# A change to a kernel

A Trainium2 kernel in Tile. Each change is traced through the code before it is run; then its result is given, and at the end why.

## The inputs

From the reference program:

~~~python
D_MODEL = 1024
BATCH = 1
SEQ = 1024
DEPTH = 1
N_MIXERS = 2
EPS = 1e-6
ATT_Q_HEADS = 16
ATT_KV_HEADS = 4
ATT_GROUP = ATT_Q_HEADS // ATT_KV_HEADS
ATT_HEAD_DIM = 64
WINDOW = 128
ATT_BLOCK = 128
REL_BUCKETS = 32
REL_MAX_DIST = 128
RET_HEADS = 4
RET_QK_DIM = D_MODEL // RET_HEADS
RET_V_DIM = 2 * RET_QK_DIM
RET_CHUNK = 128
ROPE_BASE = 10000.0
FFN_HIDDEN = -(-8 * D_MODEL // (3 * 256)) * 256
CHUNK = 64
N_MOD = 6
M_HEADS = 4
M_QK_DIM = 128
M_V_DIM = 256
M_QK_WIDTH = M_HEADS * M_QK_DIM
M_V_WIDTH = M_HEADS * M_V_DIM
CONV_WIDTH = 4
A_HEADS = 8
Q_LORA = 384
KV_LORA = 256
QK_NOPE = 128
QK_ROPE = 64
V_HEAD = 128
A_V_WIDTH = A_HEADS * V_HEAD
ROPE_THETA = 10000.0
Q_BLOCK = 128
N_BRANCHES = 2
IN_SIZES = (M_QK_WIDTH, M_QK_WIDTH, M_V_WIDTH, M_V_WIDTH, M_HEADS, M_HEADS,
            Q_LORA, KV_LORA, QK_ROPE, N_BRANCHES * D_MODEL)
D_IN = sum(IN_SIZES)
IN_SPLIT_POINTS = tuple(sum(IN_SIZES[:i + 1]) for i in range(len(IN_SIZES) - 1))
N_GROUPS = 4
def setup_inputs(seed=0):
    out = dict(first_inputs(seed))
    for name, value in second_inputs(seed + 1).items():
        if name != "x":
            out[name + "_2"] = value
    return out
def setup_inputs(seed=0):
    import zlib
    import numpy as np
    out = dict(_drawn_inputs(seed))
    spreads = {}
    factors = {'att_sink': 64.0,
     'mix_norm_pre': 3.931,
     'mix_norm_post': 2.864,
     'ffn_norm_pre': 2.675,
     'ffn_norm_post': 3.423,
     'mod_b_2': 3.458,
     'norm1_g_2': 8.0,
     'conv_b_2': 8.0,
     'igate_b_2': 64.0,
     'fgate_b_2': 7.545,
     'q_norm_g_2': 8.0,
     'kv_norm_g_2': 8.0,
     'w_uq_2': 3.751,
     'norm2_g_2': 5.39,
     'b_group_2': 7.762,
     'b_router_2': 8.0,
     'final_norm_g_2': 7.517}
    for name, (base, spread) in spreads.items():
        noise = np.random.default_rng([zlib.crc32(name.encode()), seed]).standard_normal(out[name].shape)
        drawn = base * np.exp(spread * noise) if base else spread * noise
        out[name] = __import__('jax').numpy.asarray(drawn.astype(out[name].dtype))
    for name, factor in factors.items():
        out[name] = (out[name] * factor).astype(out[name].dtype)
    return out
~~~

## The kernel

This version passes the check below. Parts that the changes do not touch are left out, as marked.

~~~python
import math
from contextlib import ExitStack
import numpy as np
import concourse.bass as bass
import concourse.tile as tile
from concourse import mybir
from concourse._compat import with_exitstack
F32 = mybir.dt.float32
F32R = mybir.dt.float32r
I32 = mybir.dt.int32
AF = mybir.ActivationFunctionType
OP = mybir.AluOpType
PSUM = bass.MemoryType.PSUM
DRAM = bass.MemoryType.DRAM
S = 1024
D = 1024
NT = 8
# ... lines 18 to 22 left out
def row_bcast(src, n, parts=128, offset=0):
    return bass.AP(tensor=src.tensor, offset=src.offset + offset, ap=[[0, parts], [1, n]])
class Kernel:
# ... lines 26 to 29 left out
        self.const = self.ctx.enter_context(self.tc.tile_pool(name="const", bufs=1))
        c = self.const
        self.ident = c.tile([128, 128], F32, name="ident")
        nc.gpsimd.memset(self.ident, 1.0)
        nc.gpsimd.affine_select(self.ident, self.ident, pattern=[[1, 128]], compare_op=OP.is_equal,
                                fill=0.0, base=0, channel_multiplier=-1)
        self.dram = self.ctx.enter_context(self.tc.tile_pool(name="dram", bufs=1, space=DRAM))
    def pools(self):
        tc, ctx = self.tc, self.ctx
        self.big = ctx.enter_context(tc.tile_pool(name="big", bufs=1))
        self.TL = self.region(3, "TL", F32R)
        self.Y = self.region(1, "Y")
        self.small = ctx.enter_context(tc.tile_pool(name="small", bufs=3))
        self.wp = ctx.enter_context(tc.tile_pool(name="wp", bufs=1))
        self.raw_bufs, self.hl_bufs = 3, 3
        self.k2p = ctx.enter_context(tc.tile_pool(name="k2p", bufs=1))
        self.ps = ctx.enter_context(tc.tile_pool(name="ps", bufs=1, space=PSUM))
    def k4(self, shape, name, dt=F32):
        return self.arena.tile(shape, dt, name=name, tag="k4", bufs=self.k4_bufs)
# ... lines 49 to 52 left out
    def k2(self, shape, name, dt=F32):
        return self.k2p.tile(shape, dt, name=name, tag="k2", bufs=4)
    def h2(self, shape, name, dt=F32):
        return self.arena.tile(shape, dt, name=name, tag="h2", bufs=8)
    def vx(self, shape, name, dt=F32):
        return self.arena.tile(shape, dt, name=name, tag="vx", bufs=4)
    def region(self, r, name, dt=F32):
        return self.big.tile([128, 8, S], dt, name=name, tag=f"R{r}")
    def pmm(self, shape=(128, 512)):
        return self.ps.tile(list(shape), F32, name="mm", tag="mm", bufs=3)
    def ptp(self, shape=(128, 512)):
        return self.ps.tile(list(shape), F32, name="pt", tag="tp", bufs=2)
    def pss(self, shape=(128, 512)):
        return self.ps.tile(list(shape), F32, name="pss", tag="s", bufs=3)
    def pany(self, shape=(128, 512)):
        self.flip = not getattr(self, "flip", False)
        return self.pmm(shape) if self.flip else self.pss(shape)
    def sm(self, name, n):
        return self.small.tile([128, 4], F32, name=name)[:, 0:n]
    def rstd(self, ss, n, scale):
        nc = self.nc
        ms = self.sm("ms", n)
        nc.vector.tensor_scalar(ms, ss, scale, EPS, op0=OP.mult, op1=OP.add)
        y = self.sm("rs", n)
        nc.vector.tensor_scalar(y.bitcast(I32), ms.bitcast(I32), -0.5, 1597463007.0, op0=OP.mult, op1=OP.add)
        t = self.sm("rt", n)
        u = self.sm("ru", n)
        def msyy():
            if n == 1:
                nc.vector.scalar_tensor_tensor(t, y, ms, y, op0=OP.mult, op1=OP.mult)
            else:
                nc.vector.tensor_tensor(t, y, ms, op=OP.mult)
                nc.vector.tensor_tensor(t, t, y, op=OP.mult)
        msyy()
        nc.vector.tensor_scalar(u, t, 0.375, -1.25, op0=OP.mult, op1=OP.add)
        nc.vector.tensor_tensor(u, u, t, op=OP.mult)
        nc.vector.scalar_tensor_tensor(y, u, 1.875, y, op0=OP.add, op1=OP.mult)
        msyy()
        nc.vector.tensor_scalar(t, t, -0.5, 1.5, op0=OP.mult, op1=OP.add)
        nc.vector.tensor_tensor(y, y, t, op=OP.mult)
        return y
    def silu_col(self, cvec, name):
        nc = self.nc
        r = self.k2([8, 128], "crow")
        nc.sync.dma_start(r, cvec.rearrange("o (k p) -> (o k) p", p=128))
        ps = self.ptp()
        nc.tensor.transpose(ps[:, 0:8], r, self.ident[0:8, 0:8])
        out = self.const.tile([128, 8], F32, name=name)
        nc.scalar.activation(out, ps[:, 0:8], AF.Silu)
        return out
    def mod_rows(self, w, j, ccol, out, offset):
        nc = self.nc
        ps = self.pss()
# ... lines 106 to 113 left out
        pt = self.ptp((128, 2, 128))
# ... lines 115 to 118 left out
    def sumsq(self, src, junk):
        nc = self.nc
        ss = self.sm("ss", 1)
        nc.scalar.activation(junk, src, AF.Square, accum_out=ss)
        return ss
    def split(self, h, l, src, engine=None):
        self.nc.scalar.activation(h, src, AF.Copy)
        (engine or self.nc.vector).tensor_tensor(l, src, f32(h), op=OP.subtract)
    def half_to_T(self, half, B):
        nc = self.nc
        for k in range(8):
            ps = self.ptp()
            for i in range(4):
                nc.tensor.transpose(ps[:, i * 128:(i + 1) * 128],
                                    self.Y[:, half * 4 + i, k * 128:(k + 1) * 128], self.ident)
            s = slice(half * 512, half * 512 + 512)
            nc.scalar.activation(self.TH[:, k, s], ps, AF.Identity, bias=B[:, k:k + 1])
            nc.vector.scalar_tensor_tensor(self.TL[:, k, s], ps, B[:, k:k + 1], f32(self.TH[:, k, s]),
                                           op0=OP.add, op1=OP.subtract)
    def raw_unit(self, src, shape=(2, 512)):
        nc = self.nc
        raw = self.wp.tile([128, 1024], F32, name="raw", bufs=self.raw_bufs)
        if not isinstance(src, list):
            src = [src]
        n0 = 0
        raw_v = raw if shape is None else raw[:, :shape[0] * shape[1]].rearrange("p (a b) -> p a b", a=shape[0])
        for s in src:
            if len(src) == 1:
                nc.sync.dma_start(raw_v, s)
            else:
                w = s.shape[-1]
                nc.sync.dma_start(raw_v[:, :, n0:n0 + w], s)
                n0 += w
        return raw
    def wunit(self, src, shape=None, k4=False, dst=None, raw=None):
        n = 1024 if shape is None else shape[0] * shape[1]
        raw = (self.raw_unit(src, shape) if raw is None else raw)[:, :n]
        if dst is not None:
            h, l = dst
        elif k4:
            h, l = self.k4([128, 1024], "uh", F32R), self.k4([128, 1024], "ul", F32R)
        else:
            h = self.wp.tile([128, 1024], F32R, name="wh", bufs=self.hl_bufs)
            l = self.wp.tile([128, 1024], F32R, name="wl", bufs=self.hl_bufs)
        h, l = h[:, :n], l[:, :n]
        self.split(h, l, raw)
        if shape is not None:
            h = h.rearrange("p (a b) -> p a b", a=shape[0])
            l = l.rearrange("p (a b) -> p a b", a=shape[0])
        return h, l
    def mm3(self, ps, triples):
        nc = self.nc
        n = len(triples)
        for i, (ah, al, bh, bl) in enumerate(triples):
            nc.tensor.matmul(ps, ah, bh, start=i == 0, stop=False)
            nc.tensor.matmul(ps, ah, bl, start=False, stop=False)
            nc.tensor.matmul(ps, al, bh, start=False, stop=i == n - 1)
# ... lines 176 to 184 left out
    def all_mods(self, *groups):
        for g in groups:
            yield from self.mod_steps(*g)
    def mod_steps(self, m, cc, vectors, late=0, wl=False):
# ... lines 189 to 193 left out
                raw = self.wp.tile([128, 1024], F32, name="raw", bufs=self.raw_bufs)
# ... lines 195 to 220 left out
        ps = self.ptp()
# ... lines 222 to 225 left out
    def block1_attention(self):
        nc, tc, a = self.nc, self.tc, self.a
        TL, Y = self.TL, self.Y
        ada_w, ada_b = a["ada_w"], a["ada_b"]
        x = a["x"]
        with ExitStack() as ctx:
            at = self.const
            wq = a["att_w_qkv"]
            def wcols(c0, n):
                return wq[0, :, c0:c0 + n].rearrange("(k p) m -> p k m", p=128)
# ... lines 236 to 313 left out
            def project(g, kvu, order, QW=None):
                KH, KL = self.k4([128, S], "KH", F32R), self.k4([128, S], "KL", F32R)
                V = self.arena.tile([128, NT, 64], F32, name="V", tag="v", bufs=2)
                Q = [[None] * 4 for _ in range(2)]
                G[g] = (KH, KL, V, Q)
                for u, half in order:
# ... lines 320 to 324 left out
                    if u is None:
# ... lines 326 to 331 left out
                        if QW is None:
                            QW = q_units(g)
# ... lines 334 to 400 left out
            G = {}
            self.r, self.suffix = {}, {"ada": "", "mod": "_2"}
            mods = self.mod_steps("ada", self.cc, (("G1", 2, (0.0, "mix_norm_post")), ("A2", 4, (1.0, "ffn_norm_pre")),
                                                   ("B2", 3, None)))
# ... lines 405 to 440 left out
    def wo_unit(self, nh, k, dst=None, raw=None):
        return self.wunit(self.wo_src(nh, k), (2, 512), dst=dst, raw=raw)
    def out_proj(self, i, nh, units):
        TH, TL = self.TH, self.TL
        s = slice(i * 128, i * 128 + 128)
        ps = self.pmm()
# ... lines 447 to 449 left out
    def out_proj_first(self):
        units = [self.wo_unit(0, k) for k in range(0, 6, 2)]
        units.append(self.wo_unit(0, 6, [self.k4([128, D], n, F32R) for n in ("uh", "ul")]))
# ... lines 453 to 459 left out
    def residual_norm(self, i, G, A, xin, xout, xt):
# ... lines 461 to 463 left out
        G, A = view(G), view(A)
# ... lines 465 to 474 left out
        nc.vector.scalar_tensor_tensor(Yi, xt, r, A, op0=OP.mult, op1=OP.mult)
        yield
    def xt_slot(self, i, last=False):
        if last:
            raw, t4 = i % 5 > 2, self.k4 if i % 5 == 2 else self.vx
        else:
            raw, t4 = i % 2, self.k4
        t = self.wp.tile([128, D], F32, name="xt", tag="raw", bufs=self.raw_bufs) if raw else t4([128, D], "xt")
        return t.rearrange("p (a b) -> p a b", a=2)
    def norms(self, make):
        live = []
        for i in range(NT):
            live.append(make(i))
            for t in live[:-4:-1]:
                next(t, None)
            yield
        for t in live[:-3:-1]:
            next(t)
        yield
        next(live[-1])
        yield
    def bcast(self, row, name):
# ... lines 497 to 503 stand in the diff
        T3h, T3l = two(self.vx, "t3h"), two(self.vx, "t3l")
        T2h, T2l, T4h, T4l = [two(self.k4, n) for n in ("t2h", "t2l", "t4h", "t4l")]
        a, b = slice(0, 512), slice(512, 1024)
        cut = lambda t: [t[k // 2][:, k % 2] for k in range(4)]
        self.T = T = {"00": ([TH[:, k, a] for k in range(4)], [TL[:, k, a] for k in range(4)]),
                      "10": ([TH[:, 4 + k, a] for k in range(4)], [TL[:, 4 + k, a] for k in range(4)]),
                      "11": ([TH[:, 4 + k, b] for k in range(4)], [TL[:, 4 + k, b] for k in range(4)]),
                      "t1": ([TH[:, k, b] for k in range(4)], [TL[:, k, b] for k in range(4)]),
# ... lines 512 to 516 left out
        def low(n, k, t):
            self.split(T[n][0][k], T[n][1][k], t)
        for k in range(4):
            B0, B1 = B[:, k:k + 1], B[:, 4 + k:5 + k]
            t1, t3 = self.k2([128, 512], "t1"), self.k2([128, 512], "t3")
            t2, t4 = self.h2([128, 512], "t2"), self.h2([128, 512], "t4")
# ... lines 523 to 528 stand in the diff
            nc.scalar.activation(h, p11, AF.Identity, bias=B1)
            V.scalar_tensor_tensor(t2, p11, B1, t1, op0=OP.add, op1=OP.subtract)
            low("t1", k, t1)
            V.tensor_tensor(t3, t2, x00, op=OP.subtract)
            low("t3", k, t3)
            V.scalar_tensor_tensor(t4, p10, B1, t2, op0=OP.add, op1=OP.subtract)
            low("t2", k, t2)
# ... lines 536 to 538 left out
    def left_sums(self, raw, w, s):
        V = self.nc.vector
        a0, a1 = raw[0][:, 0:512], raw[0][:, 512:1024]
        b0, b1 = raw[1][:, 0:512], raw[1][:, 512:1024]
        self.split(w[0], w[1], b1)
        V.tensor_tensor(b1, b0, b1, op=OP.add)
        yield
        V.tensor_tensor(b0, a0, b0, op=OP.subtract)
        V.tensor_tensor(a0, b1, a0, op=OP.subtract)
        yield
        self.split(s[2], s[3], raw[1])
        yield
        V.tensor_tensor(a1, a1, a0, op=OP.subtract)
        self.split(s[0], s[1], raw[0])
        yield
    def left_parts(self, w):
        cut = lambda h, l, n: ([h[:, n * 512 + k * 128:n * 512 + k * 128 + 128] for k in range(4)],
                               [l[:, n * 512 + k * 128:n * 512 + k * 128 + 128] for k in range(4)])
        parts = {"a11": cut(w[0], w[1], 0), "a12": cut(w[0], w[1], 1)}
        if len(w) > 2:
            parts.update(a22=cut(w[2], w[3], 0), s2=cut(w[4], w[5], 0), s4=cut(w[4], w[5], 1),
                         s3=cut(w[6], w[7], 0), s1=cut(w[6], w[7], 1))
        return parts
    def product(self, ps, a, b):
        nc = self.nc
        for k in range(4):
            (ah, al), (bh, bl) = (a[0][k], a[1][k]), (b[0][k], b[1][k])
# ... lines 566 to 571 stand in the diff
        TH, TL, Y = self.TH, self.TL, self.Y
        w_in, w_out = a["ffn_w_in"], a["ffn_w_out"]
        NH = 22
        G1, A2 = self.bcast(self.r["G1"], "G1"), self.bcast(self.r["A2"], "A2")
        B2 = self.load_cols(self.const, self.r["B2"], "B2")
        x1 = self.dram.tile([S, D], F32, name="x1")
        units = [self.wo_unit(1, 0, [self.k4([128, D], n, F32R) for n in ("uh", "ul")], self.wo_raw[0]),
# ... lines 579 to 581 left out
        rows = lambda i: slice(i * 128, i * 128 + 128)
        norms = self.norms(lambda i: self.residual_norm(i, G1, A2, a["x"][0, rows(i), :], x1[rows(i), :],
                                                        self.xt_slot(i)))
        for i in range(NT):
            self.out_proj(i, 1, units)
            next(norms)
            if i == 6:
# ... lines 589 to 715 stand in the diff
        def unit(j, dst):
            U[j] = dst
            self.split(*dst, self.raw_unit(w_out[0, j * 128:(j + 1) * 128, :], None))
        for j in range(5, 8):
            unit(j, wpt())
        OH, OL = self.region(2, "OH", F32R), self.region(3, "OL", F32R)
        for j in range(5):
            unit(j, (OH[:, j], OL[:, j]))
        Y = self.Y = self.region(1, "Y")
# ... lines 725 to 735 left out
        for at, (c, i) in enumerate(todo):
# ... lines 737 to 740 left out
            if (c, i) == (1, 7):
                G2, A3 = self.bcast(self.r["G2"], "G2"), self.bcast(self.r["A3"], "A3")
                B3 = self.load_cols(self.const, self.r["B3"], "B3")
# ... lines 744 to 771 left out
            if c < 2:
                for _ in range(2):
                    next(mods, None)
            else:
                if i == 0:
                    TH, TL = self.TH, self.TL = self.region(2, "TH", F32R), self.region(3, "TL", F32R)
                    norms = self.norms(lambda i: self.residual_norm(
                        i, G2, A3, x1[rows(i), :], self.x2[rows(i), :], self.xt_slot(i, True)))
# ... lines 780 to 795 stand in the diff
        out = []
        nk = self.a[w].shape[1] // 128
        for u, k in enumerate(range(0, nk, per)):
            m = min(per, nk - k)
            src = self.a[w][0, k * 128:(k + m) * 128, c0:c0 + n].rearrange("(k p) m -> p k m", p=128)
            h, l = self.wunit(src, (m, n), k4=u >= k4_from,
                              dst=None if dst is None else (dst[:, 2 * u], dst[:, 2 * u + 1]))
            out += [(h[:, j], l[:, j]) for j in range(m)]
        return out
    def token_rows(self, ps, i, units):
        s = slice(i * 128, i * 128 + 128)
        self.mm3(ps, [(self.TH[:, k, s], self.TL[:, k, s], units[k][0], units[k][1]) for k in range(8)])
    def col_rows(self, ps, half, u):
        s = slice(half * 512, half * 512 + 512)
        self.mm3(ps, [(u[0][:, k], u[1][:, k], self.TH[:, k, s], self.TL[:, k, s]) for k in range(8)])
# ... lines 811 to 826 stand in the diff
            nc.vector.scalar_tensor_tensor(o[:, d:], x[:, :S - d], cw[:, j * 8 + m:j * 8 + m + 1], o[:, d:],
# ... lines 828 to 901 stand in the diff
        shp = [128, heads, 64]
        hs = [128, heads, 32]
        nc.vector.tensor_tensor(tv[:, :, 0:32], xv[:, :, 32:64], cs[:, 1, i, None, 0:32].to_broadcast(hs), op=OP.mult)
# ... lines 905 to 907 left out
    def gate_rows(self):
        nc, tc = self.nc, self.tc
        LI, T1 = self.LI, self.FG
        T2, T3, T4 = self.vx([4, S], "T2"), self.vx([4, S], "T3"), self.vx([4, S], "T4")
        V = nc.vector
        V.scalar_tensor_tensor(T2, T1, -1.0, T1, op0=OP.mult, op1=OP.max)
        nc.scalar.activation(T2, T2, AF.Exp, scale=-1.0)
        V.tensor_scalar(T3, T2, 1.0, None, op0=OP.add)
        nc.scalar.activation(T4, T3, AF.Ln)
        V.scalar_tensor_tensor(T2, T3, -1.0, T2, op0=OP.add, op1=OP.subtract)
        nc.scalar.activation(T3, T4, AF.Exp, scale=-1.0)
        V.tensor_tensor(T2, T2, T3, op=OP.mult)
        V.tensor_tensor(T4, T4, T2, op=OP.subtract)
        V.scalar_tensor_tensor(T1, T1, 0.0, T4, op0=OP.min, op1=OP.subtract)
        nc.gpsimd.memset(T3, 1.0)
        nc.gpsimd.memset(T3[:, 0:S:128], 0.0)
        V.tensor_tensor_scan(T2, T3, T1, 0.0, op0=OP.mult, op1=OP.add)
        V.tensor_tensor(LI, LI, T2, op=OP.subtract)
        nc.gpsimd.memset(T3, 0.0)
        V.tensor_copy(T3[:, 128:S:128], T2[:, 127:S - 128:128])
        V.tensor_tensor_scan(T4, T3, LI, 0.0, op0=OP.add, op1=OP.max)
# ... lines 929 to 931 left out
        V.tensor_tensor(T1, T2, T4, op=OP.add)
        nc.scalar.activation(T1, T1, AF.Exp, scale=-1.0)
# ... lines 934 to 940 left out
        ps = self.ptp((128, 8, 2, 4))
# ... lines 942 to 947 left out
    def mlstm(self):
        nc, tc = self.nc, self.tc
        V = nc.vector
        qs = 128.0 ** -0.5
        R = self.region(1, "ML")
# ... lines 953 to 956 left out
        C = self.vx([128, 4, 258], "C")
        vh, vl, Ch, Cl = [self.k4([128, 4, 258], n, F32R) for n in ("vh", "vl", "Ch", "Cl")]
        SDp, qwp, kwp = [self.k4([128, 2, 4, 128], n, F32R) for n in ("SDp", "qwp", "kwp")]
        for c in range(8):
# ... lines 961 to 969 stand in the diff
            nc.gpsimd.memset(v[:, :, 256:257], 1.0)
            nc.gpsimd.memset(v[:, :, 257:258], 0.0)
            nc.sync.dma_start(v[:, :, 0:256], self.vd[s, :].rearrange("p (h d) -> p h d", h=4))
            self.split(vh, vl, v)
            Dm = self.h2([128, 4, 128], "Dm")
            nc.gpsimd.tensor_tensor(Dm, bc[:, 0:4], causal[:, None, :].to_broadcast([128, 4, 128]), op=OP.add)
# ... lines 976 to 995 left out
            for h in range(4):
                pn = self.pany((128, 258))
                terms = [(SDp[:, 0, h], SDp[:, 1, h], vh[:, h], vl[:, h])]
                if c > 0:
                    terms.append((qwp[:, 0, h], qwp[:, 1, h], Ch[:, h], Cl[:, h]))
                self.mm3(pn, terms)
                rd = self.small.tile([128, 1], F32, name="rd")
# ... lines 1003 to 1010 stand in the diff
                for h in range(4):
                    pC = self.pany((128, 258))
                    self.mm3(pC, [(kwp[:, 0, h], kwp[:, 1, h], vh[:, h], vl[:, h])])
                    if c == 0:
                        V.tensor_copy(C[:, h], pC)
                    else:
                        V.scalar_tensor_tensor(C[:, h], C[:, h], bc[:, 4 + h, 127:128], pC, op0=OP.mult, op1=OP.add)
                self.split(Ch, Cl, C)
            yield
    def block2_mixer(self, dbg=None):
# ... lines 1021 to 1031 stand in the diff
                nc.scalar.activation(t, ps, AF.Copy)
                nc.sync.dma_start(self.gd[m, :, half * 512:half * 512 + 512], t)
    def branch_m(self):
        nc, a = self.nc, self.a
        TH, TL = self.TH, self.TL
        self.tmd = self.dram.tile([8, 128, S], F32, name="tmd")
        for half in range(2):
            ys = []
            for i in range(4 * half, 4 * half + 4):
                y = self.k4([128, D], "yt")
                nc.sync.dma_start(y, self.ymd[i * 128:(i + 1) * 128, :])
                ys.append(y)
            s = slice(half * 512, half * 512 + 512)
            for k in range(8):
# ... lines 1046 to 1052 stand in the diff
            for half in range(2):
                next(latents, None)
                s = slice(half * 512, half * 512 + 512)
                g = self.h2([128, 512], "g")
                nc.sync.dma_start(g, self.gd[m, :, s])
                nc.scalar.activation(g, g, AF.Sigmoid)
                ps = self.pany()
# ... lines 1060 to 1062 left out
    def latents(self):
# ... lines 1064 to 1069 left out
        for half in range(2):
# ... lines 1071 to 1096 left out
        units = []
# ... lines 1098 to 1102 left out
        for half in range(2):
# ... lines 1104 to 1128 left out
        V = nc.vector
        scale = 192.0 ** -0.5
# ... lines 1131 to 1133 left out
        pair = {}
# ... lines 1135 to 1232 left out
        for _ in project(0):
# ... lines 1234 to 1249 left out
    def merge(self, dbg=None):
# ... lines 1251 to 1254 left out
        MH = self.MH = self.region(2, "MH", F32R)
        Gm, A4 = self.k4([128, D], "Gm"), self.k4([128, D], "A4r")
        u3 = [self.k4([128, 1024], n, F32R) for n in ("uh", "ul")]
        ML = self.ML = [f([128, S], "mgl", F32R) for f in [self.vx] * 4 + [self.k4] * 4]
# ... lines 1259 to 1278 left out
        B4 = [self.k2([128, 512], "B4r") for _ in range(2)]
        for name, dst in (("A4", [A4[:, 0:512], A4[:, 512:1024]]), ("B4", B4)):
# ... lines 1281 to 1286 left out
        self.A4, self.B4 = [self.load_cols(self.const, self.r[n], n) for n in ("A4", "B4")]
        wr = self.router_setup()
        units = []
        for nh in range(2):
# ... lines 1291 to 1326 left out
        nc, a, const = self.nc, self.a, self.const
# ... lines 1328 to 1336 left out
        ps = self.pss((128, 36))
        for k in range(8):
            nc.tensor.matmul(ps, self.B4[:, k:k + 1].to_broadcast([128, 128]), wr[:, k], start=k == 0, stop=k == 7)
        nc.vector.tensor_tensor(self.rbias, self.rbias, ps, op=OP.add)
# ... lines 1341 to 1361 left out
    def route(self, i, wr, A4, B4):
        nc, V = self.nc, self.nc.vector
# ... lines 1364 to 1384 left out
        V.scalar_tensor_tensor(L, lg, r, self.rbias, op0=OP.mult, op1=OP.add)
        G, E = L[:, 0:4], L[:, 4:36].rearrange("p (g x) -> p g x", g=4)
        gm, gi, gs, ge, gx = tmp(1), tmp(1), tmp(1), tmp(4), tmp(4)
        V.tensor_reduce(gm, G, axis=X, op=OP.max)
        V.tensor_scalar(gx, G, gm, None, op0=OP.subtract)
        nc.scalar.activation(ge, gx, AF.Exp, accum_out=gs)
        V.tensor_tensor(h, h, A4, op=OP.mult)
# ... lines 1392 to 1396 left out
        V.tensor_reduce(gi, gx, axis=X, op=OP.max)
# ... lines 1398 to 1412 left out
        V.tensor_tensor(m[1], m[1], m[0], op=OP.subtract)
        nc.scalar.activation(m[1], m[1], AF.Exp)
        V.scalar_tensor_tensor(d, m[1], 1.0, gs, op0=OP.add, op1=OP.mult)
# ... lines 1416 to 1656 left out
    def finish(self, FG, Ge, out):
        nc, V = self.nc, self.nc.vector
        R, O = self.region(2, "yl"), self.region(3, "out")
# ... lines 1660 to 1755 left out
~~~

## The check

Each version is built for the chip and then run in the instruction-level simulator with its race detector on. The run must end, and the outputs must be finite and agree with the reference within bounds. A version can fail by a data race, a semaphore race, a deadlock, NaN or inf, wrong values, a read of memory that it has not written, or a refusal by the build. The simulator fills memory that was never written with NaN and refuses most reads of bytes that still belong to an earlier tile. Tile gives a tile its slot at its first write; tiles of one tag take their slots in the order in which the code first writes them, while other ready work may be reordered; a deadlock over slots is found when the kernel is built. The race detector takes semaphore waits and drains, with what follows from them, as order. Queue order serves between TensorE's matmuls and transposes, except in the row-tile case below; on another engine it does not order a compute instruction's write after an earlier compute instruction's read, whatever the distance. It also counts as data races, when nothing orders them, two engines on one PSUM bank and 32-partition quadrant, reads included; two matmuls from different row tiles of one tiling mode into one bank and quadrant; and two Pool instructions in which different Q7 cores both read or both write the same 16 partitions, the cores being counted from each operand's start partition. A wait on an engine's compute instruction covers its earlier compute instructions. Most reads of SBUF or PSUM bytes last written under another tensor's name are refused, padding included.

## Change 1, to the kernel above

~~~diff
--- before.py
+++ after.py
@@ -497,7 +497,7 @@
         t = self.vx([128, D], name)
         self.nc.sync.dma_start(t, row_bcast(row, D))
         return t
-    def block_sums(self, B):
+    def block_sums(self, B, kept=None):
         nc, V = self.nc, self.nc.vector
         TH, TL, Y = self.TH, self.TL, self.Y
         two = lambda f, n: [f([128, 2, 512], n, F32R) for _ in range(2)]
@@ -523,6 +523,10 @@
             p00, p01 = transposed(self.ptp(), 0, k), transposed(self.ptp(), 1, k)
             x00 = self.k2([128, 512], "x00")
             nc.scalar.activation(x00, p00, AF.Identity, bias=B0)
+            if kept is not None:
+                x01 = self.k2([128, 512], "x01")
+                nc.scalar.activation(x01, p01, AF.Identity, bias=B0)
+                nc.sync.dma_start(kept[k], x01)
             V.scalar_tensor_tensor(t1, p01, B0, x00, op0=OP.add, op1=OP.subtract)
             p11, p10 = transposed(self.pany(), 1, 4 + k), transposed(self.pany(), 0, 4 + k)
             h, l = T["11"][0][k], T["11"][1][k]
@@ -566,6 +570,109 @@
             nc.tensor.matmul(ps, ah, bh, start=k == 0, stop=False)
             nc.tensor.matmul(ps, ah, bl, start=False, stop=False)
             nc.tensor.matmul(ps, al, bh, start=False, stop=k == 3)
+    def seven(self, n, src, B, norms, done, after, beside, kept=None):
+        nc, V = self.nc, self.nc.vector
+        TH, TL = self.TH, self.TL
+        W, TT = {}, {}
+        def upper(j, raw):
+            W[j] = [self.wp.tile([128, 1024], F32R, name=n, bufs=self.hl_bufs) for n in ("wh", "wl")]
+            self.split(W[j][0], W[j][1], raw)
+        def prep(j, lone):
+            raw = [self.raw_unit(u, (8, 128)) for u in src(j)]
+            if not lone:
+                upper(j, raw[0])
+            yield
+            W[j] += [self.k2([128, 512], n, F32R) for n in ("a22h", "a22l")] + [SP[:, j % 2 * 4 + n] for n in range(4)]
+            yield from self.left_sums(raw, W[j][2:4], W[j][4:])
+        def first_two(j):
+            A, T = self.left_parts(W[j]), self.T
+            TT[j] = t = {}
+            ps = self.pany()
+            self.product(ps, A["a11"], T["00"])
+            t[0] = self.h2([128, 512], "p1")
+            nc.scalar.activation(t[0], ps, AF.Copy)
+            yield
+            ps = self.pany()
+            self.product(ps, A["a12"], T["10"])
+            t[2] = self.h2([128, 512], "c11")
+            V.tensor_tensor(t[2], ps, t[0], op=OP.add)
+            done(j, 0, 0, t[2], None)
+        def pair(j, early):
+            A, T = self.left_parts(W[j]), self.T
+            for _ in () if early else first_two(j):
+                yield
+            t = TT[j]
+            def add(dst, src, *ab):
+                ps = self.pany()
+                self.product(ps, A[ab[0]], T[ab[1]])
+                V.tensor_tensor(dst, ps, src, op=OP.add)
+                return ps
+            yield
+            add(t[0], t[0], "s2", "t2")
+            yield
+            t[1], t[3] = self.h2([128, 512], "u4"), self.h2([128, 512], "c22")
+            ps = add(t[1], t[0], "s1", "t1")
+            yield
+            add(t[0], t[0], "s3", "t3")
+            V.tensor_tensor(t[3], ps, t[0], op=OP.add)
+            yield
+            add(t[0], t[0], "a22", "t4")
+            done(j, 1, 0, t[0], t[2])
+            yield
+            add(t[1], t[1], "s4", "11")
+            done(j, 0, 1, t[1], None)
+            done(j, 1, 1, t[3], t[1])
+            del W[j], TT[j]
+        C = []
+        for u in src(0):
+            C += [self.wp.tile([128, 1024], F32R, name=n, bufs=self.hl_bufs) for n in ("wh", "wl")]
+            self.split(C[-2], C[-1], self.raw_unit(u, (8, 128)))
+        upper(1, self.raw_unit(src(1)[0], (8, 128)))
+        self.T = {"00": ([TH[:, k, 0:512] for k in range(4)], [TL[:, k, 0:512] for k in range(4)]),
+                  "10": ([TH[:, 4 + k, 0:512] for k in range(4)], [TL[:, 4 + k, 0:512] for k in range(4)])}
+        parts = [self.left_parts(C[0:2]), self.left_parts(C[2:4])]
+        p1 = []
+        def usual_first():
+            t = [None, None]
+            for n, A in enumerate(parts):
+                ps = self.pany()
+                self.product(ps, A["a11"], self.T["00"])
+                p1.append(self.h2([128, 512], "p1"))
+                nc.scalar.activation(p1[n], ps, AF.Copy)
+                yield
+                ps = self.pany()
+                self.product(ps, A["a12"], self.T["10"])
+                t[n] = self.h2([128, 512], "c1")
+                V.tensor_tensor(t[n], ps, p1[n], op=OP.add)
+                done(0, n, 0, t[n], t[0])
+                yield
+        def usual_second():
+            for n, (A, p) in enumerate(zip(parts, p1)):
+                ps = self.pany()
+                self.mm3(ps, [(A[x][0][k], A[x][1][k], self.T[y][0][k], self.T[y][1][k])
+                              for x, y in (("a11", "t1"), ("a12", "11")) for k in range(4)])
+                V.tensor_tensor(p, ps, p, op=OP.add)
+                done(0, n, 1, p, p1[0])
+        f = usual_first()
+        for _ in norms:
+            next(f, None)
+        for _ in f:
+            pass
+        f = first_two(1)
+        for _ in self.block_sums(B, kept):
+            next(f, None)
+        usual_second()
+        SP = self.region(1, "SP", F32R)
+        for _ in prep(1, True):
+            pass
+        after()
+        for j in range(1, n):
+            nxt = prep(j + 1, False) if j + 1 < n else iter(())
+            for m, _ in enumerate(pair(j, j == 1)):
+                next(nxt, None)
+                beside(j, m)
+            for _ in nxt:
+                pass
     def block1_ffn(self, dbg=None):
         nc, tc, a = self.nc, self.tc, self.a
         V = nc.vector
@@ -589,127 +696,29 @@
                 self.half_to_T(0, B2)
         midd = [self.dram.tile([NH, 128, S], F32, name=n) for n in ("midh", "midl")]
         src = lambda j: [w_in[0, :, c:c + 128].rearrange("(k p) m -> p k m", p=128) for c in (j * 128, (NH + j) * 128)]
-        W, TT = {}, {}
-        def upper(j, raw):
-            W[j] = [self.wp.tile([128, 1024], F32R, name=n, bufs=self.hl_bufs) for n in ("wh", "wl")]
-            self.split(W[j][0], W[j][1], raw)
-        def prep(j, lone):
-            raw = [self.raw_unit(u, (8, 128)) for u in src(j)]
-            if not lone:
-                upper(j, raw[0])
-            yield
-            W[j] += [self.k2([128, 512], n, F32R) for n in ("a22h", "a22l")] + [SP[:, j % 2 * 4 + n] for n in range(4)]
-            yield from self.left_sums(raw, W[j][2:4], W[j][4:])
-        def first_two(j):
-            A, T = self.left_parts(W[j]), self.T
-            TT[j] = t = {}
-            ps = self.pany()
-            self.product(ps, A["a11"], T["00"])
-            t[0] = self.h2([128, 512], "p1")
-            nc.scalar.activation(t[0], ps, AF.Copy)
-            yield
-            ps = self.pany()
-            self.product(ps, A["a12"], T["10"])
-            t[2] = self.h2([128, 512], "sa")
-            V.tensor_tensor(t[2], ps, t[0], op=OP.add)
-            nc.scalar.activation(t[2], t[2], AF.Silu)
-        def out(j, half, m):
+        def done(j, c, half, t, first):
+            if c == 0:
+                nc.scalar.activation(t, t, AF.Silu)
+                return
+            V.tensor_tensor(t, t, first, op=OP.mult)
             s = slice(half * 512, half * 512 + 512)
             h, l = self.h2([128, 512], "mh", F32R), self.h2([128, 512], "ml", F32R)
-            self.split(h, l, m)
+            self.split(h, l, t)
             for d, t in zip(midd, (h, l)):
                 nc.sync.dma_start(d[j, :, s], f32(t))
-        def pair(j, early):
-            A, T = self.left_parts(W[j]), self.T
-            for _ in () if early else first_two(j):
-                yield
-            t = TT[j]
-            def add(dst, src, *ab):
-                ps = self.pany()
-                self.product(ps, A[ab[0]], T[ab[1]])
-                V.tensor_tensor(dst, ps, src, op=OP.add)
-                return ps
-            yield
-            add(t[0], t[0], "s2", "t2")
-            yield
-            t[1], t[3] = self.h2([128, 512], "u4"), self.h2([128, 512], "c22")
-            ps = add(t[1], t[0], "s1", "t1")
-            yield
-            add(t[0], t[0], "s3", "t3")
-            V.tensor_tensor(t[3], ps, t[0], op=OP.add)
-            yield
-            add(t[0], t[0], "a22", "t4")
-            V.tensor_tensor(t[0], t[0], t[2], op=OP.mult)
-            out(j, 0, t[0])
-            yield
-            add(t[1], t[1], "s4", "11")
-            nc.scalar.activation(t[1], t[1], AF.Silu)
-            V.tensor_tensor(t[3], t[3], t[1], op=OP.mult)
-            out(j, 1, t[3])
-            del W[j], TT[j]
-        C = []
-        for u in src(0):
-            C += [self.wp.tile([128, 1024], F32R, name=n, bufs=self.hl_bufs) for n in ("wh", "wl")]
-            self.split(C[-2], C[-1], self.raw_unit(u, (8, 128)))
-        upper(1, self.raw_unit(src(1)[0], (8, 128)))
-        self.T = {"00": ([TH[:, k, 0:512] for k in range(4)], [TL[:, k, 0:512] for k in range(4)]),
-                  "10": ([TH[:, 4 + k, 0:512] for k in range(4)], [TL[:, 4 + k, 0:512] for k in range(4)])}
-        parts = [self.left_parts(C[0:2]), self.left_parts(C[2:4])]
-        kept = []
-        def usual_first():
-            for n, A in enumerate(parts):
-                ps = self.pany()
-                self.product(ps, A["a11"], self.T["00"])
-                p = self.h2([128, 512], "p1")
-                nc.scalar.activation(p, ps, AF.Copy)
-                yield
-                ps = self.pany()
-                self.product(ps, A["a12"], self.T["10"])
-                t = self.h2([128, 512], "c1")
-                V.tensor_tensor(t, ps, p, op=OP.add)
-                kept.extend((p, t))
-                if n == 0:
-                    nc.scalar.activation(t, t, AF.Silu)
-                    yield
-            V.tensor_tensor(t, t, kept[1], op=OP.mult)
-            out(0, 0, t)
-        def usual_second():
-            for A, p in zip(parts, (kept[0], kept[2])):
-                ps = self.pany()
-                self.mm3(ps, [(A[x][0][k], A[x][1][k], self.T[y][0][k], self.T[y][1][k])
-                              for x, y in (("a11", "t1"), ("a12", "11")) for k in range(4)])
-                V.tensor_tensor(p, ps, p, op=OP.add)
-                if p is kept[0]:
-                    nc.scalar.activation(p, p, AF.Silu)
-            V.tensor_tensor(p, p, kept[0], op=OP.mult)
-            out(0, 1, p)
-        f = usual_first()
-        for _ in norms:
-            next(f, None)
-        for _ in f:
+        late = {}
+        def after():
+            cc2 = late["cc2"] = self.silu_col(a["c_2"], "cc2")
+            late["mods"] = self.all_mods(("ada", self.cc, (("G2", 5, (0.0, "ffn_norm_post")),), 3, True),
+                                         ("mod", cc2, (("A3", 1, (1.0, "norm1_g_2")), ("B3", 0, None), ("Gm", 2, None),
+                                                       ("A4", 4, (1.0, "norm2_g_2"))), 3, True))
+        def beside(j, n):
+            if j > 1 and n in (0, 2, 4):
+                next(late["mods"], None)
+        self.seven(NH, src, B2, norms, done, after, beside)
+        for _ in late["mods"]:
             pass
-        f = first_two(1)
-        for k, _ in enumerate(self.block_sums(B2)):
-            next(f, None)
-        usual_second()
-        SP = self.region(1, "SP", F32R)
-        for _ in prep(1, True):
-            pass
-        cc2 = self.silu_col(a["c_2"], "cc2")
-        mods = self.all_mods(("ada", self.cc, (("G2", 5, (0.0, "ffn_norm_post")),), 3, True),
-                             ("mod", cc2, (("A3", 1, (1.0, "norm1_g_2")), ("B3", 0, None), ("Gm", 2, None),
-                                           ("A4", 4, (1.0, "norm2_g_2"))), 3, True))
-        for j in range(1, NH):
-            nxt = prep(j + 1, False) if j + 1 < NH else iter(())
-            for n, _ in enumerate(pair(j, j == 1)):
-                next(nxt, None)
-                if j > 1 and n in (0, 2, 4):
-                    next(mods, None)
-            for _ in nxt:
-                pass
-        for _ in mods:
-            pass
-        mods = self.all_mods(("mod", cc2, (("B4", 3, None), ("Ge", 5, None)), 3))
+        mods = self.all_mods(("mod", late["cc2"], (("B4", 3, None), ("Ge", 5, None)), 3))
         wide = lambda f: [f([128, 1024], n, F32R) for n in ("oh", "ol")]
         wpt = lambda: [self.wp.tile([128, 1024], F32R, name=n, bufs=self.hl_bufs) for n in ("wh", "wl")]
         U = {}
@@ -780,16 +789,7 @@
                 next(norms)
                 if i == 6:
                     self.half_to_T(0, B3)
-        for _ in norms:
-            pass
-        self.qkd = self.dram.tile([8, 128, S], F32, name="qkd")
-        self.convs = [self.conv(m) for m in range(8)]
-        first = self.convs[0:3] + [self.gates()]
-        for u in first:
-            next(u)
-        self.half_to_T(1, B3)
-        for u in first:
-            next(u, None)
+        self.norms2, self.B3 = norms, B3
     def wcols(self, w, c0, n):
         return self.a[w][0, :, c0:c0 + n].rearrange("(k p) m -> p k m", p=128)
     def kunits(self, w, c0, n, per, k4_from=99, dst=None):
@@ -811,16 +811,8 @@
     def conv(self, m):
         nc = self.nc
         cw, cbias = self.cw, self.cbias
-        u = self.wunit(self.wcols("w_in_2", m * 128, 128), (8, 128))
-        x = (self.k4 if m == 2 else self.vx)([128, S], "cx")
-        for half in range(2):
-            s = slice(half * 512, half * 512 + 512)
-            ps = self.pany()
-            self.col_rows(ps, half, u)
-            nc.scalar.activation(x[:, s], ps, AF.Copy)
-            if half == 0:
-                yield
-        o = self.k4([128, S], "co")
+        x, o = self.k4([128, S], "cx"), self.k4([128, S], "co")
+        nc.sync.dma_start(x, self.qkr[m])
         nc.vector.tensor_scalar(o, x, cw[:, 24 + m:25 + m], cbias[:, m:m + 1], op0=OP.mult, op1=OP.add)
         for j in range(3):
             d = 3 - j
@@ -828,74 +820,75 @@
                                            op0=OP.mult, op1=OP.add)
         nc.scalar.activation(o, o, AF.Silu)
         nc.sync.dma_start(self.qkd[m], o)
-    def gates(self):
-        nc, a = self.nc, self.a
-        raw = self.h2([128, 8, 36], "gw")
-        nc.gpsimd.memset(raw, 0.0)
-        nc.sync.dma_start(raw[:, :, 0:4], self.wcols("w_in_2", 3072, 4))
-        nc.sync.dma_start(raw[:, :, 32:36], self.wcols("w_in_2", 3076, 4))
-        gh, gl = self.h2([128, 8, 36], "gwh", F32R), self.h2([128, 8, 36], "gwl", F32R)
-        self.split(gh, gl, raw)
-        gb = self.const.tile([36, 1], F32, name="gbias")
-        nc.sync.dma_start(gb[0:4, :], a["igate_b_2"].rearrange("o h -> h o"))
-        nc.sync.dma_start(gb[32:36, :], a["fgate_b_2"].rearrange("o h -> h o"))
-        self.LI, self.FG = self.k4([4, S], "LI"), self.k4([4, S], "FG")
-        for half in range(2):
-            s = slice(half * 512, half * 512 + 512)
-            ps = self.pany()
-            self.col_rows(ps[0:36], half, (gh, gl))
-            nc.scalar.activation(self.LI[:, s], ps[0:4], AF.Identity, bias=gb[0:4])
-            nc.scalar.activation(self.FG[:, s], ps[32:36], AF.Identity, bias=gb[32:36])
-            yield
     def block2_proj(self):
         nc, tc, a = self.nc, self.tc, self.a
         dram, const = self.dram, self.const
         W = "w_in_2"
         self.cqd = dram.tile([S, 704], F32, name="cqd")
         self.vd = dram.tile([S, D], F32, name="vd")
-        self.od = dram.tile([S, D], F32, name="od")
         self.gd = dram.tile([16, 128, S], F32, name="gd")
         self.ymd = dram.tile([S, D], F32, name="ymd")
-        for m in range(3, 8):
-            for _ in self.convs[m]:
-                pass
-        PU = self.region(1, "PU", F32R)
+        self.qkr, self.qkd, self.og = [dram.tile([8, 128, S], F32, name=n) for n in ("qkr", "qkd", "og")]
+        x01d = dram.tile([4, 128, 512], F32, name="x01d")
+        tiles = [(m * 128, self.qkr[m]) for m in range(8)] + [(2048 + m * 128, self.og[m]) for m in range(8)]
+        tiles += [(3784 + m * 128, self.gd[m]) for m in range(8, 16)]
+        def done(j, c, half, t, first):
+            nc.sync.dma_start(tiles[2 * j + c][1][:, half * 512:half * 512 + 512], t)
+        self.seven(12, lambda j: [self.wcols(W, c0, 128) for c0, _ in tiles[2 * j:2 * j + 2]], self.B3, self.norms2, done,
+                   lambda: None, lambda j, n: None, x01d)
+        for k in range(4):
+            t = self.h2([128, 512], "x01")
+            nc.sync.dma_start(t, x01d[k])
+            self.split(self.TH[:, k, 512:1024], self.TL[:, k, 512:1024], t)
         cs = self.k4([128, 2, NT, 64], "cs")
         nc.sync.dma_start(cs[:, 0], a["rope_cos"].rearrange("(i p) c -> p i c", p=128))
         nc.sync.dma_start(cs[:, 1], a["rope_sin"].rearrange("(i p) c -> p i c", p=128))
-        units = self.kunits(W, 3080, 384, 2, dst=PU)
+        gb = const.tile([36, 1], F32, name="gbias")
+        nc.sync.dma_start(gb[0:4, :], a["igate_b_2"].rearrange("o h -> h o"))
+        nc.sync.dma_start(gb[32:36, :], a["fgate_b_2"].rearrange("o h -> h o"))
+        self.LI, self.FG = self.k4([4, S], "LI"), self.k4([4, S], "FG")
+        PU = self.region(1, "PU", F32R)
+        units = []
+        for u in range(4):
+            raw = self.wp.tile([128, 1024], F32, name="raw", bufs=self.raw_bufs)[:, 0:712].rearrange("p (k c) -> p k c", k=2)
+            nc.gpsimd.memset(raw[:, :, 324:352], 0.0)
+            for c0, n, at in ((3464, 320, 0), (3072, 4, 320), (3076, 4, 352)):
+                nc.sync.dma_start(raw[:, :, at:at + n],
+                                  a[W][0, u * 256:u * 256 + 256, c0:c0 + n].rearrange("(k p) m -> p k m", p=128))
+            h, l = [PU[:, 2 * u + n, 0:712].rearrange("p (k c) -> p k c", k=2) for n in range(2)]
+            self.split(h, l, raw)
+            units += [(h[:, j], l[:, j]) for j in range(2)]
         for i in range(NT):
-            ps = self.pany((128, 384))
-            self.token_rows(ps, i, units)
-            cq = self.h2([128, 384], "cq")
-            r = self.rstd(self.sumsq(ps, cq), 1, 1.0 / 384)
-            nc.scalar.activation(cq, ps, AF.Copy, scale=r)
-            nc.sync.dma_start(self.cqd[i * 128:(i + 1) * 128, 0:384], cq)
-        units = self.kunits(W, 3464, 320, 3)
-        for i in range(NT):
-            ps = self.pany((128, 320))
+            ps = self.pany((128, 356))
             self.token_rows(ps, i, units)
             ck = self.h2([128, 320], "ck")
             r = self.rstd(self.sumsq(ps[:, 0:256], ck[:, 0:256]), 1, 1.0 / 256)
             nc.scalar.activation(ck[:, 0:256], ps[:, 0:256], AF.Copy, scale=r)
             kr = self.h2([128, 2, 64], "kr")
             nc.scalar.activation(kr[:, 0], ps[:, 256:320], AF.Copy)
+            gt = self.k2([128, 36], "gates")
+            nc.scalar.activation(gt, ps[:, 320:356], AF.Copy)
             self.rope(ck[:, 256:320], kr[:, 0], kr[:, 1], cs, i, 1)
             nc.sync.dma_start(self.cqd[i * 128:(i + 1) * 128, 384:704], ck)
+            pt, s = self.ptp((36, 128)), slice(i * 128, i * 128 + 128)
+            nc.tensor.transpose(pt, gt, self.ident)
+            nc.scalar.activation(self.LI[:, s], pt[0:4], AF.Identity, bias=gb[0:4])
+            nc.scalar.activation(self.FG[:, s], pt[32:36], AF.Identity, bias=gb[32:36])
+        for m in range(8):
+            self.conv(m)
         self.yd = dram.tile([S, D], F32, name="yd")
         z = self.k4([128, D], "zero")
         nc.gpsimd.memset(z, 0.0)
         for i in range(NT):
             nc.sync.dma_start(self.yd[i * 128:(i + 1) * 128, :], z)
-        for c0, dst, f in ((1024, self.vd, AF.Copy), (2048, self.od, AF.Sigmoid)):
-            for nh in range(2):
-                units = self.kunits(W, c0 + nh * 512, 512, 2, 3, PU if nh == 0 else None)
-                for i in range(NT):
-                    ps = self.pany()
-                    self.token_rows(ps, i, units)
-                    t = self.k2([128, 512], "vt")
-                    nc.scalar.activation(t, ps, f)
-                    nc.sync.dma_start(dst[i * 128:(i + 1) * 128, nh * 512:nh * 512 + 512], t)
+        for nh in range(2):
+            units = self.kunits(W, 1024 + nh * 512, 512, 2, 3, PU if nh else None)
+            for i in range(NT):
+                ps = self.pany()
+                self.token_rows(ps, i, units)
+                t = self.k2([128, 512], "vt")
+                nc.scalar.activation(t, ps, AF.Copy)
+                nc.sync.dma_start(self.vd[i * 128:(i + 1) * 128, nh * 512:nh * 512 + 512], t)
     def rope(self, out, x, tmp, cs, i, heads):
         nc = self.nc
         xv, tv, ov = [t.rearrange("p (h c) -> p h c", h=heads) for t in (x, tmp, out)]
@@ -961,9 +954,8 @@
             s = slice(c * 128, c * 128 + 128)
             b = 4 * (c % 2)
             qk = R[:, b].rearrange("p (m t) -> p m t", m=8)
-            og, bc, y = R[:, b + 1], R[:, b + 2].rearrange("p (m t) -> p m t", m=8), R[:, b + 3]
+            bc, y = R[:, b + 2].rearrange("p (m t) -> p m t", m=8), R[:, b + 3]
             nc.sync.dma_start(qk, self.qkd[:, :, s].rearrange("m p t -> p m t"))
-            nc.sync.dma_start(og, self.od[s, :])
             nc.sync.dma_start(bc, bass.AP(tensor=self.rr.tensor, offset=self.rr.offset + c * 128,
                                           ap=[[0, 128], [S, 8], [1, 128]]))
             v = self.vx([128, 4, 258], "v")
@@ -1003,8 +995,7 @@
                 V.tensor_scalar(rd, pn[:, 256:257], self.gc[:, c, 1, h:h + 1], None, op0=OP.max)
                 V.scalar_tensor_tensor(rd, pn[:, 256:257], -1.0, rd, op0=OP.mult, op1=OP.max)
                 V.reciprocal(rd, rd)
-                V.scalar_tensor_tensor(y[:, h * 256:h * 256 + 256], pn[:, 0:256], rd, og[:, h * 256:h * 256 + 256],
-                                       op0=OP.mult, op1=OP.mult)
+                nc.scalar.activation(y[:, h * 256:h * 256 + 256], pn[:, 0:256], AF.Copy, scale=rd)
             nc.sync.dma_start(self.ymd[s, :], y)
             yield
             if c < 7:
@@ -1021,11 +1012,25 @@
         nc, tc, a = self.nc, self.tc, self.a
         self.gate_rows()
         step = self.mlstm()
-        for m in range(16):
+        units = []
+        for k in range(0, 8, 2):
+            dst = None if k < 6 else [self.wp.tile([128, 1024], F32R, name=n, tag="raw", bufs=self.raw_bufs)
+                                      for n in ("uh", "ul")]
+            h, l = self.wunit(a["w_in_2"][0, k * 128:k * 128 + 256, 3080:3464].rearrange("(k p) m -> p k m", p=128), (2, 384),
+                              dst=dst)
+            units += [(h[:, j], l[:, j]) for j in range(2)]
+        for i in range(NT):
+            next(step)
+            ps = self.pany((128, 384))
+            self.token_rows(ps, i, units)
+            cq = self.k2([128, 384], "cq")
+            r = self.rstd(self.sumsq(ps, cq), 1, 1.0 / 384)
+            nc.scalar.activation(cq, ps, AF.Copy, scale=r)
+            nc.sync.dma_start(self.cqd[i * 128:(i + 1) * 128, 0:384], cq)
+        for m in range(8):
             u = self.wunit(self.wcols("w_in_2", 3784 + m * 128, 128), (8, 128))
             for half in range(2):
-                if (m % 2, half) != (1, 1):
-                    next(step)
+                next(step)
                 ps = self.pany()
                 self.col_rows(ps, half, u)
                 t = self.k2([128, 512], "gt")
@@ -1046,7 +1051,11 @@
                 ps = self.ptp()
                 for i in range(4):
                     nc.tensor.transpose(ps[:, i * 128:(i + 1) * 128], ys[i][:, k * 128:(k + 1) * 128], self.ident)
-                self.split(TH[:, k, s], TL[:, k, s], ps)
+                g = self.h2([128, 512], "og")
+                nc.sync.dma_start(g, self.og[k, :, s])
+                nc.scalar.activation(g, g, AF.Sigmoid)
+                nc.vector.tensor_tensor(g, ps, g, op=OP.mult)
+                self.split(TH[:, k, s], TL[:, k, s], g)
         latents = self.latents()
         for m in range(8):
             u = self.wunit(self.wcols("w_branch_m_2", m * 128, 128), (8, 128))
~~~

### Trace

**Step 1: hunks in order.**
- `block_sums` gains `kept`, and with it a `k2` tile `x01`, one more ACT read of `p01` and a DMA.
- `seven` lifts the Winograd code out of `block1_ffn`, with callbacks `done`, `after`, `beside`; tags `wh`/`wl`, `raw`, `h2`, `k2`, `R1`, `mm`/`s`.
- `block1_ffn` calls it with `NH`, and its tail stores `self.norms2, self.B3`.
- `conv` becomes a plain function reading `qkr`; `gates` goes.
- `block2_proj`: `seven(12, ...)`, restoring of `TH`/`TL`, a 356-column projection, gates by transpose, V.
- `mlstm` loses `og`; `block2_mixer` gains the 384-column projection; `branch_m` applies the output gate.

**Step 2: does block 1 keep its arithmetic?** In `pair(j)`, `done(j,0,0,t[2],None)` applies Silu. `done(j,1,0,t[0],t[2])` multiplies and splits to `midd`. `done(j,0,1,t[1],None)` is Silu, and `done(j,1,1,t[3],t[1])` multiplies. These are the old four operations in the old order. For j = 0, `done(0,1,0,t[1],t[0])` multiplies the second `c1` by the Silu of the first, and `usual_second` does the same with `p1`. The loop in `done` rebinds `t` only after its split. `late["mods"]` is set in `after()`, before any `beside`. The same steps of `mods` run. Block 1 is unchanged.

**Step 3: the kept block.** Per k, `k2` is first written by `x00`, `x01`, `t1`, `t3`: four tiles on `bufs=4`, against three before. Does trip k = 1 block? Its `x00` needs one slot of trip 0. `x00` is last read in the printed lines by `V.tensor_tensor(t3, t2, x00, ...)`, `x01` by its DMA, `t1` and `t3` by `low`. None of these needs a tile of trip 1, and `first_two(1)` takes `h2`, not `k2`. Trips 1 to 3 therefore proceed. Lines 536 to 538 are left out.

ACT reads `p01` for `x01`, and VectorE reads it for `t1`. The Trainium skill's PSUM page counts two engines reading one bank and quadrant as a collision. Both reads are of one PSUM tile, and Tile serializes same-bank pairs of two engines within a tensor. No collision remains.

**Step 4: state on entering the second `seven`.** After eight `next(norms)`, two yields remain; `for _ in norms` drains them before `block_sums` reads `Y`. `half_to_T(0, B3)` has filled the columns 0:512 that "00" and "10" name. `xt_slot(i, True)` gives i = 5 and 6 to `vx` and i = 7 to `k4`, so no `raw` slot stays with the norms. `T3h`/`T3l` need four `vx` slots; G2, A3 and the two `xt` tiles end with the norms, and these writes come later. C and `upper(1)` fill three `wh`/`wl` slots, as in block 1. `SP` takes R1 once the transposes have read `Y`.

**Step 5: indices.** `tiles` has 8 + 8 + 8 = 24 entries for 12 pairs. j = 0 is columns 0 and 128 to `qkr[0]`, `qkr[1]`; j = 4 is 2048 and 2176 to `og[0]`, `og[1]`; j = 11 is 3784 + 14·128 and 3784 + 15·128 to `gd[14]`, `gd[15]`. `IN_SIZES` puts o at 2048, the gates at 3072 and 3076, q-lora at 3080, kv at 3464, branches at 3784. All agree. `done` stores each output once for halves 0 and 1 with no activation, as the old `gd` copy did. h2 need is smaller than in block 1, since no `mh`/`ml` are made.

**Step 6: is TH whole afterwards?** `block_sums` put `t1` in `TH[:, k, 512:1024]` for k < 4 and x11 in rows 4 to 7. The restore loop reads `x01d[k]`, which is p01 plus B0, and splits it into rows 0 to 3. The write follows the matmuls on `t1` through Tile's tracking of `TH`. Rows 4 to 7 hold "11", high and low, which is the real value. The DRAM write of `x01d` precedes its read by the same tracking. TH and TL are complete.

**Step 7: 356 columns.** `raw` gets 0:320, 320:324, 324:352 (memset) and 352:356, which is every column of both k, so no NaN enters. 712 fits 1024, and 356 fp32 is 1424 bytes, within a bank. `pt` is [36,128], from a [128,36] input and the 128 identity. ACT reads start at partitions 0 and 32, legal quadrant starts. `LI` and `FG` are filled over eight i of 128 columns before `gate_rows`.

`PU` takes R1 after `SP`. V uses PU only for nh = 1, rewriting it after the earlier units are read; nh = 0 takes three `wh` pairs and one `k4` pair. On `k4`, `cs`, `LI` and `FG` are followed by `cx`/`co` pairs; with two long-lived tiles and eight or more slots (block 1 holds eight T2/T4 tiles), this turns over.

**Step 8: conv.** `x` comes whole from `qkr[m]`, both halves written by `done`, and `o` goes to `qkd[m]`. `qkd` is now created before `conv` runs. `self.cw` and `self.cbias` are set in unseen lines, no later than the old `conv` needed them.

**Step 9: mixer counts and slots.** The old loop called `next(step)` 32 − 8 = 24 times; now it is 8 + 16 = 24, so the bare `next` meets no new exhaustion. On `raw`, the last unit needs raw(6), then `uh`, `ul`: three slots, taken in that first-write order because the dst tiles are written only by the split, with raws 2 and 4 already free. Three `wh` pairs stay until i = 7, and then the m loop reuses them. No cycle forms unless an unseen `mlstm` line takes `raw` or `wh`, which the printed lines give no sign of. `cqd[:, 0:384]` is written before `branch_m` starts `latents`.

**Step 10: the gate moved.** `y` is now pn times `rd`, by ACT with a [128,1] scale; `rd` depends on VectorE's reads of pn, so the two engines are ordered. In `branch_m`, `ps` block k holds features k·128 by tokens of the half, matching `og[k, :, s]`; VectorE has one PSUM input. Sigmoid times value commutes with the transpose, so the values agree. Whether a left-out line still names `og` or `od` cannot be seen; the printed uses are all gone.

**Step 11: forecast.** No fault stands. Riskiest is the overwritten quarter of TH/TL, closed by `self.split(self.TH[:, k, 512:1024], self.TL[:, k, 512:1024], t)`; next is the tight `k2` rotation, closed by releases that never wait on a later trip. A pass is expected, with slot pressure in unseen lines the remaining doubt.

Verdict before the run: it passes the check (chance of passing: 82 in 100).

### Result

The version passed the check. It also gave the right result on a Trainium2 chip.

## Why change 1 passed

A near version deadlocked:

~~~text
DeadlockException: Deadlock detected!
Tile wh_13454 (needed by I-13456, InstActivation from kernel.py::125) is waiting for a slot of tag 'wh' (without tag= or offset=, a tile's tag is its name) of pool 'wp' (bufs=3); all of that tag's slots are held by wh_13436, wh_13442, wh_13448.
Tile raw_14446 (needed by I-14447, InstDMACopy from kernel.py::150) is waiting for a slot of tag 'raw' (without tag= or offset=, a tile's tag is its name) of pool 'wp' (bufs=3); all of that tag's slots are held by raw_13452, raw_14249, raw_14437.
[cut]
~~~

From that version to this one:

~~~diff
--- before.py
+++ after.py
@@ -1013,4 +1013,19 @@
         self.gate_rows()
         step = self.mlstm()
+        units = []
+        for k in range(0, 8, 2):
+            dst = None if k < 6 else [self.wp.tile([128, 1024], F32R, name=n, tag="raw", bufs=self.raw_bufs)
+                                      for n in ("uh", "ul")]
+            h, l = self.wunit(a["w_in_2"][0, k * 128:k * 128 + 256, 3080:3464].rearrange("(k p) m -> p k m", p=128), (2, 384),
+                              dst=dst)
+            units += [(h[:, j], l[:, j]) for j in range(2)]
+        for i in range(NT):
+            next(step)
+            ps = self.pany((128, 384))
+            self.token_rows(ps, i, units)
+            cq = self.k2([128, 384], "cq")
+            r = self.rstd(self.sumsq(ps, cq), 1, 1.0 / 384)
+            nc.scalar.activation(cq, ps, AF.Copy, scale=r)
+            nc.sync.dma_start(self.cqd[i * 128:(i + 1) * 128, 0:384], cq)
         for m in range(8):
             u = self.wunit(self.wcols("w_in_2", 3784 + m * 128, 128), (8, 128))
@@ -1022,13 +1037,4 @@
                 nc.scalar.activation(t, ps, AF.Copy)
                 nc.sync.dma_start(self.gd[m, :, half * 512:half * 512 + 512], t)
-        units = self.kunits("w_in_2", 3080, 384, 2)
-        for i in range(NT):
-            next(step)
-            ps = self.pany((128, 384))
-            self.token_rows(ps, i, units)
-            cq = self.k2([128, 384], "cq")
-            r = self.rstd(self.sumsq(ps, cq), 1, 1.0 / 384)
-            nc.scalar.activation(cq, ps, AF.Copy, scale=r)
-            nc.sync.dma_start(self.cqd[i * 128:(i + 1) * 128, 0:384], cq)
     def branch_m(self):
         nc, a = self.nc, self.a
~~~

The weak place is the 384-column projection in `block2_mixer`. `token_rows` reads `units[k]` for k = 0 to 7, so the first token tile already needs all four two-row units, and none can be released before i = 7. Pool `wp` gives `wh` and `wl` only three slots each.

The near version called `self.kunits("w_in_2", 3080, 384, 2)`. With `k4_from=99` and `dst=None`, all four units took `wh`. Its message shows `wh_13454` needed by an activation while `wh_13436`, `wh_13442` and `wh_13448` hold every slot: the fourth split waits for units whose readers wait for that split. The stuck `raw_14446` is likely a consequence, with `raw_13452` probably the fourth unit's unsplit source.

The passing version writes `dst = None if k < 6 else [...]` with `tag="raw"`. Three units take `wh`/`wl`. The fourth needs three `raw` slots: its source, `uh` and `ul`, taken after the first three sources have been split. The later `m` loop waits only for matmuls that can run.

In the earlier kernel `dst=PU` put these units in region R1. The rule comes from the code and the message: tiles that must live together must not outnumber their tag's slots. The move ahead of the `m` loop alone was not run.

The trace in hindsight. The forecast was right, and step 9 decided it: it counted `raw(6)`, `uh`, `ul` as three `raw` slots and three `wh` pairs held to i = 7. Recounting gives the same, and 8 + 16 = 24 steps. Step 6 rested on a left-out line for the low part of "11", step 7 on an unprinted `k4_bufs`, step 8 on unseen `cw` and `cbias`, and steps 3, 9 and 10 each named unseen lines. The pass settles those doubts for this build; the chip run separately confirms the right result there.

To carry over. When a projection whose every token tile reads all weight units is moved away from a dedicated region, count the units live at once against the slots of each tag, and include the source tile when the split writes into that same tag.
